# A change to a kernel

A Trainium2 kernel in Tile for eight cores. Each change is traced through the code before it is run; then its result is given, and at the end why.

## The inputs

From the reference program:

~~~python
D_MODEL = 1024
BATCH = 1
SEQ = 1024
DEPTH = 2
A_HEADS = 8
A_HEAD_DIM = 64
A_WIDTH = A_HEADS * A_HEAD_DIM
DILATED_CONFIGS = ((128, 1), (512, 4), (2048, 16))
A_BLOCK = 128
A_SPAN = A_BLOCK * max(d for _, d in DILATED_CONFIGS)
B_WIDTH = 512
B_GROUP = 16
B_GROUPS = B_WIDTH // B_GROUP
B_STATE = 64
AB_WIDTH = A_WIDTH + B_WIDTH
AB_IN = 3 * A_WIDTH + B_WIDTH + AB_WIDTH
C_HEADS = 8
C_DK = 128
C_DV = 128
C_CONV = 4
C_CHUNK = 64
C_WIDTH = C_HEADS * C_DV
QKV_WIDTH = 2 * C_HEADS * C_DK + C_WIDTH
C_IN = QKV_WIDTH + C_WIDTH + 2 * C_HEADS
REL_BUCKETS = 32
REL_MAX_DIST = 2048
N_EVEN = (DEPTH + 1) // 2
N_ODD = DEPTH // 2
EPS = 1e-6
kernel_name = "hybrid_dilated_s5_gdn_block"
~~~

The reference program's inputs, by name, type and shape, before any split over the cores:

~~~text
x: bfloat16 [1, 1024, 1024]
c: bfloat16 [1, 1024]
ada_w: bfloat16 [2, 1024, 3072]
ada_b: bfloat16 [2, 3072]
pre_g: bfloat16 [2, 1024]
post_g: bfloat16 [2, 1024]
rel_bias: bfloat16 [32, 8]
ab_w_in: bfloat16 [1, 1024, 3072]
ab_w_out: bfloat16 [1, 1024, 1024]
s5_a_re: bfloat16 [1, 32, 64]
s5_a_im: bfloat16 [1, 32, 64]
s5_log_dt: bfloat16 [1, 32]
s5_b_re: bfloat16 [1, 32, 64, 16]
s5_b_im: bfloat16 [1, 32, 64, 16]
s5_c_re: bfloat16 [1, 32, 16, 64]
s5_c_im: bfloat16 [1, 32, 16, 64]
s5_d: bfloat16 [1, 512]
s5_glu_w: bfloat16 [1, 512, 512]
s5_glu_b: bfloat16 [1, 512]
gdn_w_in: bfloat16 [1, 1024, 4112]
gdn_conv: bfloat16 [1, 4, 3072]
gdn_a_log: bfloat16 [1, 8]
gdn_dt_bias: bfloat16 [1, 8]
gdn_norm_g: bfloat16 [1, 128]
gdn_w_out: bfloat16 [1, 1024, 1024]
~~~

## The kernel

This version passes the check below. Parts that the changes do not touch are left out, as marked.

~~~python
import math
import numpy as np
import ml_dtypes
import concourse.bass as bass
from concourse import mybir
from concourse.kernels.custom_comms.mesh import tile_mesh_allgather_device, tile_mesh_alltoall_device
RG = [list(range(8))]
BF = mybir.dt.bfloat16
F32 = mybir.dt.float32
FR = mybir.dt.float32r
ALU = mybir.AluOpType
ACTF = mybir.ActivationFunctionType
AX = mybir.AxisListType
EPS = 1e-6
NEG = -1.0e30
MAGIC = 12582912.0
TWOPI = 6.2831850
DBG = None
TAGS = {}
for _i, _names in enumerate((
        ("xa", "wo0", "HTa", "FIN"), ("XTt", "wo1"), ("w1", "Pm0"), ("w2", "Pm1"), ("ws", "Pm2"), ("y2", "Pm3"), ("yi", "Pm4"), ("PP", "Pm5"), ("RO", "Pm6"), ("xo", "ht_own"), ("cb_", "lmk_"), ("bb", "x_"), ("yg", "egl"), ("G4", "qss"), ("sgt", "onesf"), ("mg0", "mg1"), ("mexp", "gg"), ("adw0", "adw1"), ("oh", "ks"), ("W0s", "UW", "gluw"), ("W0", "ZT"),
        ("tmps", "ET"), ("rot", "DG"), ("tv", "DE"), ("tg", "OT"), ("RR", "CD"), ("dr", "Xt"), ("SG", "RT"), ("MT", "AQ"),
        ("MN", "vs"), ("V1", "qT"), ("OY", "kd"), ("RGt", "kw"), ("UVt", "ksT"), ("QF", "qe"), ("KF", "X"),
        ("O4", "AT"), ("VV", "xx_"), ("GG", "og"), ("HT", "RO1"), ("R8", "ST"),
        ("vrow_s", "sgT"), ("xn1", "x2"), ("MNf", "yg4"))):
    for _n in _names:
        TAGS[_n] = "t%d" % _i
ALL8 = ("core_a", "core_b", "hbm")
def input_shard_spec():
    return {
        "ada_w": (None, None, ALL8),
        "ada_b": (None, ALL8),
        "rel_bias": (None, ALL8),
        "s5_a_re": (None, ALL8, None),
        "s5_a_im": (None, ALL8, None),
        "s5_log_dt": (None, ALL8),
        "s5_b_re": (None, ALL8, None, None),
        "s5_b_im": (None, ALL8, None, None),
        "s5_c_re": (None, ALL8, None, None),
        "s5_c_im": (None, ALL8, None, None),
        "s5_d": (None, ALL8),
    }
def _t5_bucket(dist):
    dist = np.maximum(dist, 0)
    max_exact = 16
    large = max_exact + (np.log(np.maximum(dist, 1) / max_exact) / math.log(2048 / max_exact) * 16).astype(np.int32)
    large = np.minimum(large, 31)
    return np.where(dist < max_exact, dist, large).astype(np.int32)
def _consts():
    bf = ml_dtypes.bfloat16
    ident = np.eye(128, dtype=np.float32)
    Fm = np.zeros((128, 8, 112), np.float32)
    for s in range(8):
        for m in range(16):
            Fm[s * 16 + m, s, 48 + m] = 0.5
    Z = np.zeros((128, 4, 240), np.float32)
    for g in range(4):
        for m in range(16):
            Z[g * 16 + m, g, 112 + m] = 1.0
    rep = np.zeros((128, 128), np.float32)
    for s in range(8):
        for m in range(16):
            rep[m, s * 16 + m] = 1.0
    lm = np.zeros((128, 7, 64), np.float32)
    i = np.arange(128)
    for l in range(7):
        b = 1 << l
        cols = np.concatenate([np.arange(s, s + b) for s in range(0, 128, 2 * b)])
        blk_i = i // b
        blk_j = cols // b
        lm[:, l, :] = -((blk_i[:, None] == blk_j[None, :] + 1)).astype(np.float32)
    mT = np.where(i[:, None] <= i[None, :], 0.0, NEG).astype(np.float32)
    cb = np.concatenate([ident, Fm.reshape(128, -1), Z.reshape(128, -1), rep, lm.reshape(128, -1), mT, ident[::-1]], axis=1)
    offs = {}
    o = 0
    for n, w in (("ident", 128), ("F", 896), ("Z", 960), ("rep", 128), ("lm", 448), ("mT", 128), ("J", 128)):
        offs[n] = (o, w)
        o += w
    p = np.arange(128)
    im = (p >= 64).astype(np.float32)
    phV = -0.25 * im
    phG = 0.25 * im
    ph = np.zeros((128, 5, 4, 8), np.float32)
    ll = np.zeros((128, 5, 4, 8), np.float32)
    lV = np.arange(8, dtype=np.float32)
    for n, (base, add, l0) in enumerate([(phV, .25, 0), (phV, 0, 0), (phG, .5, 1), (phG, .25, 1), (phG, 0, 1)]):
        ph[:, n] = (base + add)[:, None, None]
        ll[:, n] = (lV[::-1] if n < 2 else lV + l0)[None, None, :]
    kk = np.broadcast_to(np.arange(128, dtype=np.float32), (128, 128))
    triu = (i[:, None] <= i[None, :]).astype(np.float32)
    cf = np.concatenate([ident, ph.reshape(128, -1), ll.reshape(128, -1), kk, triu], axis=1).astype(np.float32)
    foffs = {}
    o = 0
    for n, w in (("ident", 128), ("ph", 160), ("ll", 160), ("kk", 128), ("triu", 128)):
        foffs[n] = (o, w)
        o += w
    x = np.arange(1152)
    d = x - 127
    dc = np.clip(d, 0, 1023)
    mult = (dc <= 128).astype(int) + ((dc % 4 == 0) & (dc <= 512)).astype(int) + (dc % 16 == 0).astype(int)
    mult = np.where(d < 0, 0, mult)
    oh = np.zeros((34, 2, 1152), np.float32)
    bk = _t5_bucket(dc)
    oh[bk, 0, x] = 1.0
    lnm = np.where(mult > 0, np.log(np.maximum(mult, 1)), NEG).astype(np.float32)
    hi = lnm.astype(bf).astype(np.float32)
    lo = np.where(mult > 0, lnm - hi, 0.0)
    oh[32, 0] = hi
    oh[33, 0] = lo
    idx = np.clip(1023 - x + 127, 0, 1151)
    oh[:, 1] = oh[:, 0][:, idx]
    return cb.astype(bf), offs, cf.astype(bf), foffs, oh.reshape(34, 2304).astype(bf)
def kernel(tc, ins, outs):
    nc = tc.nc
    V, A, G, T, SP = nc.vector, nc.scalar, nc.gpsimd, nc.tensor, nc.sync
    dbg = DBG or (lambda *a: None)
    cbn, co, cfn, fo, ohn = _consts()
    cb_d = nc.inline_tensor(cbn, name="c_bf")
    cf_d = nc.inline_tensor(cfn, name="c_f32")
    oh_d = nc.inline_tensor(ohn, name="c_oh")
    vrow_d = nc.dram_tensor("vrow", [1, 2304], BF)
    import contextlib
    with contextlib.ExitStack() as es:
        sb = es.enter_context(tc.tile_pool(name="sb", bufs=1))
        ps = es.enter_context(tc.tile_pool(name="ps", bufs=4, space=bass.MemoryType.PSUM))
        psb = es.enter_context(tc.tile_pool(name="psb", bufs=2, space=bass.MemoryType.PSUM))
        wk = es.enter_context(tc.tile_pool(name="wk", bufs=2))
        def P1(shape=(128, 512), dt=F32, tag="mm"):
            return ps.tile(list(shape), dt, tag=tag, name="p1")
        def P2(shape=(128, 1024), dt=F32):
            return psb.tile(list(shape), dt, tag="big", name="p2")
        def S(name, shape, dt=BF):
            return sb.tile(list(shape), dt, name=name, tag=TAGS.get(name, name))
        def warm(rhs, n):
            pw = P1([128, 4, 128])
            for _ in range(n):
                mm(pw[:], ident, rhs, start=True, stop=True)
        last_mm = {}
        nosync = mybir.DependencyInfo(mybir.DependencyClass.NoSync, mybir.DependencyReason.DATA)
        def mm(out, lhsT, rhs, **kw):
            m = T.matmul(out, lhsT, rhs, **kw)
            key = out.name
            if key in last_mm:
                tc.add_manual_dep(m.ins, last_mm[key], nosync, reason="psum group order")
            last_mm[key] = m.ins.name
            return m
        def bc(ap, shape):
            return ap.to_broadcast(list(shape))
        def after(d, i):
            tc.add_manual_dep(d.ins, i.ins.name, mybir.DependencyInfo(mybir.DependencyClass.Sync, mybir.DependencyReason.DATA), reason="load order")
        cfb = S("cfb", [128, cfn.shape[1]])
        cT = S("cT", [8, 128])
        rows = S("rows", [64, 128])
        pid = SP.partition_id()
        xo = S("xo", [128, 1024])
        xa = S("xa", [128, 8, 1024])
        A.dma_start(out=cT[:], in_=ins["c"][0].rearrange("(k p) -> k p", p=128))
        A.dma_start(out=cfb[:], in_=cf_d[:, :])
        rb = S("rb", [34, 1])
        oh = S("oh", [34, 2304])
        V.memset(rb[32:34, :], 1.0)
        A.dma_start(out=rows[0:6, :], in_=ins["ada_b"].rearrange("l (j p) -> (l j) p", p=128))
        adw = [S("adw0", [128, 8, 384]), S("adw1", [128, 8, 384])]
        SP.dma_start(out=adw[0][:], in_=ins["ada_w"][0].rearrange("(k p) n -> p k n", p=128))
        SP.dma_start(out=xo[:], in_=ins["x"][0, bass.ds(pid * 128, 128), :])
        A.dma_start(out=rb[0:32, :], in_=ins["rel_bias"][:, :])
        A.dma_start(out=oh[:], in_=oh_d[:, :])
        A.dma_start(out=rows[6:22, :], in_=ins["pre_g"].rearrange("l (k p) -> (l k) p", p=128))
        A.dma_start(out=rows[22:38, :], in_=ins["post_g"].rearrange("l (k p) -> (l k) p", p=128))
        A.dma_start(out=rows[38:39, :], in_=ins["gdn_norm_g"][:, :])
        W0 = S("W0", [128, 8, 6, 64])
        w_in = ins["ab_w_in"][0].rearrange("(k p) n -> p k n", p=128)
        for j, base in enumerate((0, 512, 1536, 1024, 2048, 2560)):
            SP.dma_start(out=W0[:, :, j, :], in_=w_in[:, :, bass.ds(pid * 64 + base, 64)])
        s5a = S("s5a", [4, 2, 2, 64])
        s5c = S("s5c", [64, 2, 2, 64])
        s5b = S("s5b", [128, 2, 4, 16])
        ldt = S("ldt", [128, 4])
        s5d = S("s5d", [4, 16])
        cb = S("cb", [128, cbn.shape[1]])
        glb = S("glb", [4, 128])
        def loads2(i):
            def L(eng, o, i_, dep=True):
                d = eng.dma_start(out=o, in_=i_)
                if dep:
                    after(d, i)
            for r in range(8):
                L(SP, xa[:, r, :], ins["x"][0, 128 * r:128 * r + 128, :], r >= 2)
            L(A, ldt[:], ins["s5_log_dt"][0:1, :].to_broadcast([128, 4]))
            for c, na in enumerate(("s5_a_re", "s5_a_im")):
                L(A, s5a[:, c], ins[na][0].unsqueeze(1).to_broadcast([4, 2, 64]))
            for c, na in enumerate(("s5_b_re", "s5_b_im")):
                for h in range(2):
                    L(SP, s5b[64 * h:64 * h + 64, c], ins[na][0].rearrange("g p m -> p g m"))
            for c, na in enumerate(("s5_c_re", "s5_c_im")):
                L(SP, s5c[:, c], ins[na][0].rearrange("g m p -> (g m) p").unsqueeze(1).to_broadcast([64, 2, 64]))
            L(SP, cb[:], cb_d[:, :])
            L(SP, s5d[:], ins["s5_d"][0].rearrange("(g m) -> g m", m=16))
            L(SP, glb[:], ins["s5_glu_b"][0].rearrange("(k p) -> k p", p=128))
        def cbs(n):
            o, w = co[n]
            return cb[:, o:o + w]
        def cfs(n):
            o, w = fo[n]
            return cf[:, o:o + w]
        ident = cfb[:, 0:128]
        cf = S("cf", [128, cfn.shape[1]], F32)
        ones = S("ones", [128, 128])
        V.memset(ones[:], 1.0)
        nh = S("nh", [128, 16], F32)
        V.memset(nh[:], -0.5)
        def rsq(out, ss, n, scale, eps):
            t = wk.tile([128, 16], F32, name="rsq_t")
            V.tensor_scalar(t[:, 0:n], ss, scale, eps, ALU.mult, ALU.add)
            G.tensor_tensor(out, t[:, 0:n], nh[:, 0:n], ALU.pow)
        QF = S("QF", [128, 1024], FR)
        KF = S("KF", [128, 1024], FR)
        V.tensor_scalar(QF[64:128, :], bc(ones[64:128, 0:1], [64, 1024]), 0.0, None, ALU.mult)
        V.tensor_scalar(KF[64:128, :], bc(ident[64:128, 64:65], [64, 1024]), 1.0, None, ALU.mult)
        st = S("st", [128, 16], F32)
        G.tensor_copy(cf[:], cfb[:])
        sq = wk.tile([128, 1024], BF, name="junk")
        A.activation(sq[:], xo[:], ACTF.Square, accum_out=st[:, 0:1])
        rsq(st[:, 1:2], st[:, 0:1], 1, 1.0 / 1024, EPS)
        pc = P1([128, 8], BF)
        T.transpose(pc[:], cT[:], ident[0:8, 0:8])
        cth = S("cth", [128, 8], F32)
        A.activation(cth[:], pc[:], ACTF.Tanh, scale=0.5)
        ch = S("ch", [128, 8], F32)
# ... lines 230 to 236 left out
        def ada(l):
# ... lines 238 to 246 left out
            mg = S("mg%d" % l, [128, 8, 4], F32)
            tile_mesh_allgather_device(tc, mg[:], mo[:], "R p f -> S p R f", replica_groups=RG)
            md = S("md%d" % l, [128, 8, 3], F32)
            V.tensor_copy(md[:], mg[:, :, 0:3])
# ... lines 251 to 254 left out
            V.tensor_tensor(gp[:], mf[:, 16:24], cols[:, 22 + 8 * l:30 + 8 * l], ALU.mult)
            return mf, gs, gp, mg
        mf0, gs0, gp0, mg0 = ada(0)
        def bcast_gp(l, gp):
            gpb = S("gpb%d" % l, [128, 8, 128])
            dg = S("dg", [128, 8, 128])
            G.tensor_tensor(dg[:], bc(ident.unsqueeze(1), [128, 8, 128]), bc(gp[:].unsqueeze(2), [128, 8, 128]), ALU.mult)
            for h in range(2):
                pb = P1()
                mm(pb[:], ones[:], dg[:, 4 * h:4 * h + 4, :].rearrange("p k d -> p (k d)"), start=True, stop=True)
                A.copy(gpb[:, 4 * h:4 * h + 4, :].rearrange("p k d -> p (k d)"), pb[:])
            return gpb
        vrow = S("vrow_s", [1, 2304])
        for j0 in range(0, 2304, 512):
# ... lines 269 to 271 left out
            A.copy(vrow[:, j0:j1], pv[:, 0:j1 - j0])
        SP.dma_start(out=vrow_d[:, :], in_=vrow[:])
        MT = S("MT", [128, 1024])
        MN = S("MN", [128, 1024])
        vt = vrow_d[:, :]
        MNf = S("MNf", [128, 1024])
        SP.dma_start(out=MT[:], in_=bass.AP(vt.tensor, 0, [[1, 128], [1, 1024]]))
        SP.dma_start(out=MNf[:], in_=bass.AP(vt.tensor, 1152, [[1, 128], [1, 1024]]))
        XT = S("XTt", [128, 8, 1024])
        def x_tr(r):
            pt = P1([128, 8, 128], BF)
            for k in range(8):
                T.transpose(pt[:, k, :], xa[:, r, 128 * k:128 * k + 128], ident)
            if r != 7:
                A.copy(XT[:, :, 128 * r:128 * r + 128], pt[:])
            else:
                V.tensor_copy(XT[:, :, 128 * r:128 * r + 128], pt[:])
        for r in range(4):
            x_tr(r)
        W0s = S("W0s", [128, 8, 512])
        for k in range(8):
            V.tensor_scalar(W0s[:, k, 0:128], W0[:, k, 0:2, :].rearrange("p a b -> p (a b)"), gs0[:, k:k + 1], None, ALU.mult)
            E_ = G if k < 4 else V
# ... lines 295 to 311 left out
        RR = S("RR", [128, 1024], F32)
# ... lines 313 to 317 left out
        SG = S("SG", [128, 1024])
        qf = [None]
        def proj(h, c):
            pz = P1()
            steps = [(128 * c, k) for k in range(8)] + ([(384, k) for k in range(8)] if c == 0 else [])
            for i_, (co_, k) in enumerate(steps):
                mm(pz[:], W0s[:, k, co_:co_ + 128], XT[:, k, 512 * h:512 * h + 512],
                         start=(i_ == 0), stop=(i_ == len(steps) - 1))
            hs = slice(512 * h, 512 * h + 512)
            zr = wk.tile([128, 512], F32, name="zr")
# ... lines 328 to 333 left out
            else:
                th = wk.tile([128, 512], F32, name="th")
# ... lines 336 to 340 left out
        x_tr(5)
        pa = P1([128, 2, 4], BF)
        for c in range(2):
            T.transpose(pa[:, c, :], s5a[:, c].rearrange("g h p -> g (h p)"), ident[0:4, 0:4])
        av = S("av", [128, 2, 4], F32)
        V.tensor_copy(av[:], pa[:])
        are, aim = av[:, 0, :], av[:, 1, :]
        pcc = P1([128, 2, 64], BF)
# ... lines 349 to 352 left out
        CC = S("CC", [128, 4, 16])
# ... lines 354 to 362 left out
        def reduce_turns(t, tmp, E=V):
            E.tensor_scalar(tmp, t, MAGIC, MAGIC, ALU.add, ALU.subtract)
            E.tensor_tensor(t, t, tmp, ALU.subtract)
# ... lines 366 to 396 left out
        A.activation(an, an, ACTF.Sin, scale=TWOPI)
        A.activation(c1f, c1f, ACTF.Sin, scale=TWOPI)
# ... lines 399 to 434 left out
        VV = S("VV", [128, 4, 15, 16])
        G.memset(VV[:], 0.0)
        tv = S("tv", [128, 2, 4, 8, 16], F32)
        GG = S("GG", [128, 2, 4, 8, 16])
# ... lines 439 to 457 left out
        gluw = S("gluw", [128, 4, 512])
        after(SP.dma_start(out=gluw[:], in_=ins["s5_glu_w"][0].rearrange("(k p) n -> p k n", p=128)), qf_i)
        wo0 = S("wo0", [128, 8, 1024])
        after(SP.dma_start(out=wo0[:], in_=ins["ab_w_out"][0].rearrange("(k p) n -> p k n", p=128)), qf_i)
        after(SP.dma_start(out=adw[1][:], in_=ins["ada_w"][1].rearrange("(k p) n -> p k n", p=128)), qf_i)
        W1 = S("W1", [128, 8, 512])
        w_in1 = ins["gdn_w_in"][0].rearrange("(k p) n -> p k n", p=128)
        for j in range(4):
            after(SP.dma_start(out=W1[:, :, 128 * j:128 * j + 128], in_=w_in1[:, :, bass.ds(pid * 128 + 1024 * j, 128)]), qf_i)
        Wba = S("Wba", [128, 8, 16])
        after(SP.dma_start(out=Wba[:], in_=w_in1[:, :, 4096:4112]), qf_i)
        cvr = S("cvr", [4, 3, 128])
        after(SP.dma_start(out=cvr[:], in_=ins["gdn_conv"][0].rearrange("t (w c) -> t w c", w=3)[:, :, bass.ds(pid * 128, 128)]), qf_i)
        alg = S("alg", [128, 2, 8])
        after(SP.dma_start(out=alg[:, 0], in_=ins["gdn_a_log"][0:1, :].to_broadcast([128, 8])), qf_i)
        after(SP.dma_start(out=alg[:, 1], in_=ins["gdn_dt_bias"][0:1, :].to_broadcast([128, 8])), qf_i)
        flip = cbs("J")
        for h in range(2):
# ... lines 476 to 484 left out
        OY = S("OY", [128, 8, 128])
# ... lines 486 to 491 left out
        U = S("U", [128, 4, 128])
        A.copy(U[:], pU[:])
        mxs = S("mxs", [128, 8], F32)
        def maxima(qb):
# ... lines 496 to 500 left out
            junk = wk.tile([128, 1024], BF, name="junk")
# ... lines 502 to 521 left out
        TT = S("TT", [128, 4, 128])
        A.copy(TT[:].rearrange("p g c -> p (g c)"), pTT[:].rearrange("p g t m -> p (g t m)"))
        DD = S("DD", [128, 4, 128])
# ... lines 525 to 528 left out
        HT = S("HT", [128, 2, 4, 128])
# ... lines 530 to 546 left out
        PP = S("PP", [128, 2, 4, 129])
# ... lines 548 to 550 left out
        def scores(qb):
            p2 = P2([128, 8, 128])
            for j0 in range(0, qb + 1, 4):
                j1 = min(qb + 1, j0 + 4)
                mm(p2[:, j0:j1, :], flip, MT[:, 128 * j0:128 * j1].rearrange("p (a b) -> p a b", b=128), start=True, stop=False)
                for dl in range(j0, j1):
                    kb = qb - dl
                    mm(p2[:, dl, :], KF[:, 128 * kb:128 * kb + 128], QF[:, 128 * qb:128 * qb + 128], start=False, stop=(dl == j1 - 1))
            PT = wk.tile([128, 8, 128], BF, name="PT")
            A.activation(PT[:, 0:qb + 1, :], p2[:, 0:qb + 1, :], ACTF.Exp)
            return PT
        def attend(hb):
            pO = ps.tile([128, 4, 65], F32, tag="mm", name="pO")
            def pv(qq, PT):
                qb = 4 * hb + qq
                for dl in range(qb + 1):
                    mm(pO[:, qq, :], PT[:, dl, :], V1[:, qb - dl, :], start=(dl == 0), stop=(dl == qb))
            PTs = scores(4 * hb)
            for qq in range(4):
                nxt = scores(4 * hb + qq + 1) if qq < 3 else None
                pv(qq, PTs)
                PTs = nxt
            rden = wk.tile([128, 4, 1], F32, name="rden")
            V.reciprocal(rden[:], pO[:, :, 64:65])
            On = wk.tile([128, 4, 64], BF, name="On")
# ... lines 576 to 587 left out
        CD = S("CD", [128, 12, 128])
# ... lines 589 to 592 left out
        RGt = S("RGt", [128, 8, 128])
        tile_mesh_alltoall_device(tc, RGt[:], SG[:].rearrange("p (j t) -> p j t", j=8), replica_groups=RG)
        pY = P1([128, 4, 128])
        for g in range(4):
# ... lines 597 to 611 left out
        for h in range(2):
# ... lines 613 to 617 left out
            if h:
                A.copy(oyv, pO[64:128].rearrange("p s k -> p k s"))
            else:
                V.tensor_copy(oyv, pO[64:128].rearrange("p s k -> p k s"))
        attend(1)
# ... lines 623 to 627 left out
        RO = S("RO", [128, 8, 128])
        tile_mesh_alltoall_device(tc, RO[:], OY[:], replica_groups=RG)
        warm(gpb0[:, 0:4, :], 8)
        wo1 = S("wo1", [128, 8, 1024])
        SP.dma_start(out=wo1[:], in_=ins["gdn_w_out"][0].rearrange("(k p) n -> p k n", p=128))
        def post_mm(py, O, w, ks, last):
            for h in range(2):
                for k in ks:
                    mm(py[:, 512 * h:512 * h + 512], O[:, k, :], w[:, k, 512 * h:512 * h + 512], start=(k == 0), stop=(k == last))
# ... lines 637 to 661 left out
        def post(py, gpb, xres, xnew, sqs=None):
            ssp = wk.tile([128, 2], F32, name="ssp")
            jk = wk.tile([128, 512], BF, name="jk")
            for h in range(2):
                A.activation(jk[:], py[:, 512 * h:512 * h + 512], ACTF.Square, accum_out=ssp[:, h:h + 1])
            sst = wk.tile([128, 2], F32, name="sst")
            V.tensor_scalar(sst[:, 0:1], ssp[:, 0:1], ssp[:, 1:2], 1.0 / 1024, ALU.add, ALU.mult)
            V.tensor_scalar(sst[:, 0:1], sst[:, 0:1], EPS, None, ALU.add)
            G.tensor_tensor(sst[:, 1:2], sst[:, 0:1], nh[:, 0:1], ALU.pow)
            for h in range(2):
                hs = slice(512 * h, 512 * h + 512)
                tm = wk.tile([128, 512], F32, name="tm")
                V.scalar_tensor_tensor(tm[:], py[:, hs], sst[:, 1:2], gpb[:].rearrange("p k d -> p (k d)")[:, hs], ALU.mult, ALU.mult)
                V.tensor_tensor(xnew[:, hs], tm[:], xres[:, hs], ALU.add)
                if sqs is not None:
                    jq = wk.tile([128, 512], BF, name="jk")
                    A.activation(jq[:], xnew[:, hs], ACTF.Square, accum_out=sqs[:, h:h + 1])
# ... lines 679 to 691 left out
        QT = S("QT", [128, 8, 6], F32)
        QS = S("QS", [128, 8, 6], F32)
        for h in (1, 0):
# ... lines 695 to 697 left out
            for k_ in range(4):
                k = 4 * h + k_
                if k % 2:
                    V.tensor_scalar(ht_own[:, k, :], pt1[:, k_, :], gs1[:, k:k + 1], mf1[:, k:k + 1], ALU.mult, ALU.add)
                else:
                    A.activation(ht_own[:, k, :], pt1[:, k_, :], ACTF.Identity, scale=gs1[:, k:k + 1], bias=mf1[:, k:k + 1])
        onesf = S("onesf", [128, 128], F32)
# ... lines 705 to 729 left out
        A.activation(QS[:, :, 4], pgc[:, 1, :], ACTF.Exp)
        with tc.collective(replica_groups=RG, shared_outs=[HTa[:], QT[:]], sems=3) as cc_:
            for i, h in enumerate((1, 0)):
                cc_.remote_dma_broadcast_einops(HTa[:, h].rearrange("p r k t -> p r (k t)"), ht_own[:, 4 * h:4 * h + 4, :].rearrange("p k t -> p (k t)"),
                                                remote_sem=cc_.sems[i], repeat="R p f -> S p R f")
            cc_.remote_dma_broadcast_einops(QT[:], QS[:], remote_sem=cc_.sems[2], rearrange="R P S F -> S P R F")
            for i, h in enumerate((1, 0)):
                cc_.wait_inc(cc_.sems[i], 16, acquire=[HTa[:, h]])
            cc_.wait_inc(cc_.sems[2], 16, acquire=[QT[:]])
        ZT = S("ZT", [128, 3, 1027])
        G.memset(ZT[:, :, 0:3], 0.0)
# ... lines 741 to 745 left out
        X = S("X", [128, 8, 128])
# ... lines 747 to 750 left out
        DG = S("DG", [128, 8, 128], F32)
        DE = S("DE", [128, 8, 128], FR)
        G.tensor_tensor(DG[:], cfi, bc(QT[:, :, 1:2], [128, 8, 128]), ALU.mult)
        G.tensor_tensor(DE[:], cfi, bc(QT[:, :, 3:4], [128, 8, 128]), ALU.mult)
        def gemm(pz, w, h, kk=(4, 5, 6, 7, 0, 1, 2, 3)):
            for k in kk:
                mm(pz.rearrange("p (r t) -> p r t", r=4), W1[:, k, 128 * w:128 * w + 128], HTa[:, k // 4, 4 * h:4 * h + 4, k % 4, :],
                   start=(k == 4), stop=(k == 3))
        def zt_copy(w, h, pz, e):
            dst = ZT[:, w, 3 + 512 * h:3 + 512 * h + 512]
            if e is A:
                A.copy(dst, pz)
            else:
                V.tensor_copy(dst, pz)
        def zt(w, h, e):
            pz = P1()
            gemm(pz[:], w, h)
            zt_copy(w, h, pz[:], e)
        pkq = [P2(), P2()]
        def kq_part(i, h, kk):
            gemm(pkq[i][:, 512 * h:512 * h + 512], 1 - i, h, kk)
        def kq_copy(i, h, e):
            zt_copy(1 - i, h, pkq[i][:, 512 * h:512 * h + 512], e)
        def conv_nat(w, hb):
            pcn = P1([128, 4, 128])
            for q in range(4):
                for t in range(4):
                    o = 128 * (4 * hb + q) + t
                    mm(pcn[:, q, :], ZT[:, w, o:o + 128], CD[:, 4 * w + t, :], start=(t == 0), stop=(t == 3))
            return pcn[:].rearrange("p q d -> p (q d)")
        def conv_tr(w, h):
            pcn = P1()
            for t in range(4):
                o = 512 * h + t
                mm(pcn[:], CD[:, 4 * w + t, :], ZT[:, w, o:o + 512], start=(t == 0), stop=(t == 3))
            return pcn[:]
        def silu2(out, p):
            th = wk.tile([128, 512], F32, name="th")
            A.activation(th[:], p, ACTF.Tanh, scale=0.5)
            V.scalar_tensor_tensor(out, th[:], 1.0, p, ALU.add, ALU.mult)
# ... lines 791 to 797 left out
        ET = S("ET", [128, 8, 128], F32)
        RT = S("RT", [128, 8, 128])
        AQ = S("AQ", [128, 8, 128])
# ... lines 801 to 809 left out
        def k_half(hb):
            cs_ = slice(4 * hb, 4 * hb + 4)
            p = conv_nat(1, hb)
            silu2(ks[:, cs_, :].rearrange("p c d -> p (c d)"), p)
        def k_norm(hb):
            cs_ = slice(4 * hb, 4 * hb + 4)
            pk = P1([128, 4, 128], BF)
            for q in range(4):
                c = 4 * hb + q
                jj = wk.tile([128, 128], BF, name="jj")
                A.activation(jj[:], ks[:, c, :], ACTF.Square, accum_out=kss[:, c:c + 1])
                T.transpose(pk[:, q, :], ks[:, c, :], ident)
            V.tensor_copy(ksT[:, cs_, :], pk[:])
            rsq(rn[:, cs_], kss[:, cs_], 4, 1.0, 4 * EPS)
            V.tensor_tensor(bn[:, cs_], rn[:, cs_], beta[:, cs_], ALU.mult)
            V.tensor_tensor(rnb2[:, cs_], rn[:, cs_], bn[:, cs_], ALU.mult)
        def decay(hb):
            pe_ = P1([128, 4, 128])
            pf_ = pe_[:].rearrange("p q d -> p (q d)")
            mm(pf_, onesf[:], DG[:, 4 * hb:4 * hb + 4, :].rearrange("p q d -> p (q d)"), start=True, stop=False)
            mm(pe_[:], ident, bc(cbs("mT").unsqueeze(1), [128, 4, 128]), start=False, stop=True)
            for q in range(4):
                c = 4 * hb + q
                A.activation(ET[:, c, :], pe_[:, q, :], ACTF.Exp, bias=QT[:, c, 5:6])
        def rt_half(hb):
            p_ = P1([128, 4, 128])
            for q in range(4):
                c = 4 * hb + q
                mm(p_[:, q, :], ksT[:, c, :], ksT[:, c, :], start=True, stop=True)
            for q in range(4):
                c = 4 * hb + q
                V.scalar_tensor_tensor(RT[:, c, :], p_[:, q, :], rnb2[:, c:c + 1], ET[:, c, :], ALU.mult, ALU.mult)
        def q_half(h):
            silu2(qT[:, 512 * h:512 * h + 512], conv_tr(0, h))
        pss_ = []
        def q_norm(h):
            if h == 0:
                pss_.append(P2([128, 8, 16]))
            q2 = wk.tile([128, 512], BF, name="jk")
            G.tensor_tensor(q2[:], qT[:, 512 * h:512 * h + 512], qT[:, 512 * h:512 * h + 512], ALU.mult)
            for q in range(4):
                mm(pss_[0][:, 4 * h + q, 0:1], q2[:, 128 * q:128 * q + 128], ones[:, 0:1], start=True, stop=True)
            if h == 1:
                rsq(rnq[:], pss_[0][:, :, 0], 8, 1.0, 4 * EPS)
                V.tensor_scalar(rnq[:], rnq[:], 128.0 ** -0.5, None, ALU.mult)
        def aq_half(hb):
            p_ = P1([128, 4, 128])
            for q in range(4):
                c = 4 * hb + q
                mm(p_[:, q, :], ksT[:, c, :], qT[:, 128 * c:128 * c + 128], start=True, stop=True)
            for q in range(4):
                c = 4 * hb + q
                V.scalar_tensor_tensor(AQ[:, c, :], p_[:, q, :], rn[:, c:c + 1], ET[:, c, :], ALU.mult, ALU.mult)
        def qe_half(h):
            pg_ = P1()
            hs = slice(512 * h, 512 * h + 512)
            mm(pg_[:], onr[:], DE[:, 4 * h:4 * h + 4, :].rearrange("p q d -> p (q d)"), start=True, stop=True)
            V.tensor_tensor(qe[:, hs], pg_[:], qT[:, hs], ALU.mult)
        def v_half(h):
            silu2(vs[:, 4 * h:4 * h + 4, :].rearrange("p c d -> p (c d)"), conv_nat(2, h))
            for q in range(4):
                c = 4 * h + q
                G.tensor_scalar(vs[:, c, :], vs[:, c, :], irn[:, c:c + 1], None, ALU.mult)
        def kdw(h):
            cs_ = slice(4 * h, 4 * h + 4)
            V.tensor_tensor(kdn[:, cs_], rn[:, cs_], QT[:, cs_, 2], ALU.mult)
            V.reciprocal(irn[:, cs_], rn[:, cs_])
            V.tensor_scalar(irn[:, cs_], irn[:, cs_], 0.5, None, ALU.mult)
            for q in range(4):
                c = 4 * h + q
                V.tensor_scalar(kd[:, c, :], ks[:, c, :], kdn[:, c:c + 1], None, ALU.mult)
                A.activation(kw[:, c, :], ks[:, c, :], ACTF.Copy, scale=QT[:, c, 3:4])
        lmv = cbs("lm").rearrange("p (l c) -> p l c", l=7)
        def level(l, gq):
            b = 1 << l
            nb = 64 // b
            Pm = Pms[l]
            def cv(t, par, cs_):
                return t[:, cs_, :].rearrange("p c (n two b) -> p c n two b", two=2, b=b)[:, :, :, par, :]
            def cv2(t, par, cs_):
                return t[:, cs_, :].rearrange("p c (n two b) -> p (c n) two b", two=2, b=b)[:, :, par, :]
            mk4 = bc(lmv[:, l, :].rearrange("p (n b) -> p n b", b=b).unsqueeze(1), [128, 4, nb, b])
            cs_ = slice(4 * gq, 4 * gq + 4)
            pp = P1([128, 4, 64])
            for q in range(4):
                c = 4 * gq + q
                mm(pp[:, q, :].rearrange("p (n b) -> p n b", b=b), RT[:, c, :], cv(X, 0, slice(c, c + 1))[:, 0], start=True, stop=True)
            V.tensor_tensor(cv(Pm, 0, cs_), pp[:].rearrange("p q (n b) -> p q n b", b=b), mk4, ALU.mult)
            px = P1([128, 2, 4, 64])
            for q in range(4):
                c = 4 * gq + q
                v2 = px[:, 1, q, :].rearrange("p (n b) -> p n b", b=b)
                mm(v2, ident, cv(Xt, 1, slice(c, c + 1))[:, 0], start=True, stop=False)
                mm(v2, Pm[:, c, :], cv(Xt, 1, slice(c, c + 1))[:, 0], start=False, stop=True)
                if l < 6:
                    v1 = px[:, 0, q, :].rearrange("p (n b) -> p n b", b=b)
                    mm(v1, Xt[:, c, :], cv(Pm, 0, slice(c, c + 1))[:, 0], start=True, stop=True)
            if l < 6:
                V.tensor_tensor(cv2(X, 0, cs_), px[:, 0].rearrange("p q (n b) -> p (q n) b", b=b), cv2(X, 0, cs_), ALU.add)
            A.copy(cv2(Xt, 1, cs_), px[:, 1].rearrange("p q (n b) -> p (q n) b", b=b))
        for i in range(2):
            for h in range(2):
                kq_part(i, h, range(4, 8))
        kq_part(0, 0, range(0, 4))
        kq_copy(0, 0, V)
        kq_part(0, 1, range(0, 4))
        kq_copy(0, 1, A)
        k_half(0)
        decay(0)
        kq_part(1, 0, range(0, 4))
        kq_copy(1, 0, V)
        k_norm(0)
        k_half(1)
        rt_half(0)
        decay(1)
        kq_part(1, 1, range(0, 4))
        kq_copy(1, 1, A)
        k_norm(1)
        fill = [lambda: q_half(0), lambda: (q_half(1), kdw(0)), lambda: zt(2, 0, A), lambda: (aq_half(0), q_norm(0)), lambda: kdw(1),
                lambda: zt(2, 1, A), lambda: aq_half(1), lambda: q_norm(1),
                lambda: v_half(0), lambda: v_half(1), lambda: qe_half(0), lambda: qe_half(1)]
        level(0, 0)
        rt_half(1)
        level(0, 1)
        fill.pop(0)()
        for l in range(1, 7):
            for gq in range(2):
                level(l, gq)
                if fill:
                    fill.pop(0)()
        UW = S("UW", [128, 8, 2, 128])
        AT = S("AT", [128, 8, 128])
        QW = S("QW", [128, 8, 128])
        ST = S("ST", [128, 8, 128])
        G.memset(ST[:, 0, :], 0.0)
        oss = S("oss", [128, 8], F32)
        orn = S("orn", [128, 8], F32)
        rq2 = S("rq2", [128, 8], F32)
        og = S("og", [128, 8, 128])
        OT = S("OT", [128, 8, 128])
        po = P2([128, 8, 128])
        V.tensor_tensor(rq2[:], rnq[:], rnq[:], ALU.mult)
        V.tensor_scalar(rq2[:], rq2[:], 1.0 / 128, None, ALU.mult)
        V.tensor_scalar(rnq[:], rnq[:], 0.5, None, ALU.mult)
        def uw(c):
            pu = P1([128, 2, 128])
            mm(pu[:, 0, :], Xt[:, c, :], vs[:, c, :], start=True, stop=True)
            mm(pu[:, 1, :], Xt[:, c, :], kw[:, c, :], start=True, stop=True)
            A.activation(UW[:, c], pu[:], ACTF.Copy, scale=bn[:, c:c + 1])
        def trans(c):
            pa_ = P1([128, 2, 128])
            mm(pa_[:, 0, :], UW[:, c, 1, :], kd[:, c, :], start=True, stop=True)
            mm(pa_[:, 1, :], UW[:, c, 1, :], AQ[:, c, :], start=True, stop=True)
            V.scalar_tensor_tensor(AT[:, c, :], cfs("ident"), QT[:, c, 4:5], pa_[:, 0, :], ALU.mult, ALU.subtract)
            V.tensor_tensor(QW[:, c, :], qe[:, 128 * c:128 * c + 128], pa_[:, 1, :], ALU.subtract)
        def step(c):
            p_ = P1([128, 128])
            mm(p_[:], kd[:, c, :], UW[:, c, 0, :], start=True, stop=False)
            mm(p_[:], AT[:, c, :], ST[:, c, :], start=False, stop=True)
            V.tensor_copy(ST[:, c + 1, :], p_[:])
        def output(c):
            mm(po[:, c, :], AQ[:, c, :], UW[:, c, 0, :], start=True, stop=False)
            mm(po[:, c, :], QW[:, c, :], ST[:, c, :], start=False, stop=True)
            jo = wk.tile([128, 128], BF, name="jj")
            A.activation(jo[:], po[:, c, :], ACTF.Square, accum_out=oss[:, c:c + 1])
        def out_norm(cs_):
            V.tensor_tensor(oss[:, cs_], oss[:, cs_], rq2[:, cs_], ALU.mult)
            rsq(orn[:, cs_], oss[:, cs_], cs_.stop - cs_.start, 1.0, EPS)
            V.tensor_tensor(orn[:, cs_], orn[:, cs_], rnq[:, cs_], ALU.mult)
        def out_scale(c):
            if c % 2:
                A.activation(og[:, c, :], po[:, c, :], ACTF.Copy, scale=orn[:, c:c + 1])
            else:
                V.tensor_scalar(og[:, c, :], po[:, c, :], orn[:, c:c + 1], None, ALU.mult)
        def out_tr(h):
            cs_ = slice(4 * h, 4 * h + 4)
            pt_ = P1([128, 4, 128], BF)
            for q in range(4):
                T.transpose(pt_[:, q, :], og[:, 4 * h + q, :], ident)
            V.scalar_tensor_tensor(OT[:, cs_, :].rearrange("p c d -> p (c d)"), pt_[:].rearrange("p c d -> p (c d)"), cols[:, 38:39],
                                   sgT[:, 512 * h:512 * h + 512], ALU.mult, ALU.mult)
        def uw(c):
            pu = P1([128, 2, 128])
            mm(pu[:, 0, :], Xt[:, c, :], vs[:, c, :], start=True, stop=True)
            mm(pu[:, 1, :], Xt[:, c, :], kw[:, c, :], start=True, stop=True)
            A.activation(UW[:, c], pu[:], ACTF.Copy, scale=bn[:, c:c + 1])
        def trans(c):
            pa_ = P1([128, 2, 128])
            mm(pa_[:, 0, :], UW[:, c, 1, :], kd[:, c, :], start=True, stop=True)
            mm(pa_[:, 1, :], UW[:, c, 1, :], AQ[:, c, :], start=True, stop=True)
            V.scalar_tensor_tensor(AT[:, c, :], cfs("ident"), QT[:, c, 4:5], pa_[:, 0, :], ALU.mult, ALU.subtract)
            V.tensor_tensor(QW[:, c, :], qe[:, 128 * c:128 * c + 128], pa_[:, 1, :], ALU.subtract)
        def step(c):
            p_ = P1([128, 128])
            mm(p_[:], kd[:, c, :], UW[:, c, 0, :], start=True, stop=False)
            mm(p_[:], AT[:, c, :], ST[:, c, :], start=False, stop=True)
            V.tensor_copy(ST[:, c + 1, :], p_[:])
        def output(c):
            mm(po[:, c, :], AQ[:, c, :], UW[:, c, 0, :], start=True, stop=False)
            mm(po[:, c, :], QW[:, c, :], ST[:, c, :], start=False, stop=True)
            jo = wk.tile([128, 128], BF, name="jj")
            A.activation(jo[:], po[:, c, :], ACTF.Square, accum_out=oss[:, c:c + 1])
        def finish_half(h):
            cs_ = slice(4 * h, 4 * h + 4)
            V.tensor_tensor(oss[:, cs_], oss[:, cs_], rq2[:, cs_], ALU.mult)
            rsq(orn[:, cs_], oss[:, cs_], 4, 1.0, EPS)
            V.tensor_tensor(orn[:, cs_], orn[:, cs_], rnq[:, cs_], ALU.mult)
            pt_ = P1([128, 4, 128], BF)
            for q in range(4):
                c = 4 * h + q
                if q % 2:
                    A.activation(og[:, c, :], po[:, c, :], ACTF.Copy, scale=orn[:, c:c + 1])
                else:
                    V.tensor_scalar(og[:, c, :], po[:, c, :], orn[:, c:c + 1], None, ALU.mult)
            for q in range(4):
                T.transpose(pt_[:, q, :], og[:, 4 * h + q, :], ident)
            V.scalar_tensor_tensor(OT[:, cs_, :].rearrange("p c d -> p (c d)"), pt_[:].rearrange("p c d -> p (c d)"), cols[:, 38:39],
                                   sgT[:, 512 * h:512 * h + 512], ALU.mult, ALU.mult)
        pg4 = P2()
        def gate(c):
            h, k0 = c // 2, 4 * (c % 2)
            for k in range(k0, k0 + 4):
                mm(pg4[:, 512 * h:512 * h + 512].rearrange("p (r t) -> p r t", r=4), W1[:, k, 384:512], HTa[:, k // 4, 4 * h:4 * h + 4, k % 4, :],
                   start=(k == 0), stop=(k == 7))
            if k0:
                silu2(sgT[:, 512 * h:512 * h + 512], pg4[:, 512 * h:512 * h + 512])
        uw(0)
        uw(1)
        trans(0)
        for c in range(8):
            if c < 6:
                uw(c + 2)
            if c < 7:
                trans(c + 1)
                step(c)
            if c < 4:
                gate(c)
            output(c)
            if c == 4:
                out_norm(slice(0, 4))
            if c == 6:
                out_norm(slice(4, 6))
                for q in range(4):
                    out_scale(q)
        out_tr(0)
        out_norm(slice(6, 8))
        out_scale(4)
        out_scale(5)
        warm(OT[:, 0:4, :], 5)
        out_scale(6)
        out_scale(7)
        out_tr(1)
        warm(OT[:, 0:4, :], 6)
        RO1 = S("RO1", [128, 8, 128])
        tile_mesh_alltoall_device(tc, RO1[:], OT[:], replica_groups=RG)
        x2 = S("x2", [128, 1024])
        py1 = P2()
        post_mm(py1, RO1, wo1, range(8), 7)
        post(py1, gpb1, x1, x2)
        FIN = S("FIN", [128, 8, 1024])
        tile_mesh_allgather_device(tc, FIN[:], x2[:], "R p f -> S p R f", replica_groups=RG)
        SP.dma_start(out=outs[0][0].rearrange("(r p) d -> p r d", p=128), in_=FIN[:])
~~~

## The check

Each version is built for the chip and then run in the instruction-level simulator with its race detector on. The run must end, and the outputs must be finite and agree with the reference within bounds. A version can fail by a data race, a semaphore race, a deadlock, NaN or inf, wrong values, a read of memory that it has not written, or a refusal by the build. The simulator fills memory that was never written with NaN and refuses most reads of bytes that still belong to an earlier tile. Tile gives a tile its slot at its first write; tiles of one tag take their slots in the order in which the code first writes them, while other ready work may be reordered; a deadlock over slots is found when the kernel is built. The race detector takes semaphore waits and drains, with what follows from them, as order. Queue order serves between TensorE's matmuls and transposes, except in the row-tile case below; on another engine it does not order a compute instruction's write after an earlier compute instruction's read, whatever the distance. It also counts as data races, when nothing orders them, two engines on one PSUM bank and 32-partition quadrant, reads included; two matmuls from different row tiles of one tiling mode into one bank and quadrant; and two Pool instructions in which different Q7 cores both read or both write the same 16 partitions, the cores being counted from each operand's start partition. A wait on an engine's compute instruction covers its earlier compute instructions. Most reads of SBUF or PSUM bytes last written under another tensor's name are refused, padding included.

## Change 1, to the kernel above

~~~diff
--- before.py
+++ after.py
@@ -26,6 +26,7 @@
     for _n in _names:
         TAGS[_n] = "t%d" % _i
 ALL8 = ("core_a", "core_b", "hbm")
+from concourse.libnrt import TRN2_NUM_CORES_PER_NODE, PhysicalAddress, get_dma_mask_from_physical, logical_to_physical_core_id
 def input_shard_spec():
     return {
         "ada_w": (None, None, ALL8),
@@ -1067,5 +1068,22 @@
         post_mm(py1, RO1, wo1, range(8), 7)
         post(py1, gpb1, x1, x2)
         FIN = S("FIN", [128, 8, 1024])
-        tile_mesh_allgather_device(tc, FIN[:], x2[:], "R p f -> S p R f", replica_groups=RG)
-        SP.dma_start(out=outs[0][0].rearrange("(r p) d -> p r d", p=128), in_=FIN[:])
+        node = TRN2_NUM_CORES_PER_NODE
+        out_v = outs[0][0].rearrange("(r p) d -> p r d", p=128)
+        with tc.collective(replica_groups=RG, shared_outs=[FIN[:]], sems=1) as cf:
+            for arm in tc.SwitchCoreId([mybir.EngineType.Pool, mybir.EngineType.SP]):
+                r = arm.logical % 8
+                def phys(q):
+                    return logical_to_physical_core_id(arm.logical - r + q, arm.node_id_4) % node
+                def mask_to(a, b):
+                    return get_dma_mask_from_physical(a, b)
+                if r:
+                    pa = PhysicalAddress.from_phys(phys(0), node_id=arm.node_id_4)
+                    cf.remote_dma(FIN[:, r, :], x2[:], remote_sem=cf.sems[0], pid=pa.pnc, routing_id=pa.rid,
+                                  dma_engine_mask=mask_to(phys(r), phys(0)))
+                else:
+                    cf.wait_entry_barrier(synchronizes=[FIN[:]])
+                    n_in = sum(bin(mask_to(phys(q), phys(0))).count("1") for q in range(1, 8))
+                    cf.wait_inc(cf.sems[0], n_in, acquire=[FIN[:]])
+                    SP.dma_start(out=out_v[:, 0, :], in_=x2[:])
+                    SP.dma_start(out=out_v[:, 1:8, :], in_=FIN[:, 1:8, :])
~~~

### Trace

1. The diff, hunk by hunk.
- Hunk 1 imports `TRN2_NUM_CORES_PER_NODE`, `PhysicalAddress`, `get_dma_mask_from_physical` and `logical_to_physical_core_id`.
- Hunk 2 removes the final all-gather into `FIN` and the output DMA that every core ran. It adds a collective with `shared_outs=[FIN[:]]` and `sems=1`, and a per-core switch over Pool and SP. Seven arms send `x2` into `FIN[:, r, :]`. One arm waits and issues two SP DMAs to `outs[0]`.
- Python names rebound: `cf`, `r`, `pa`. Pool tags: `FIN` (t0, shared with `xa`, `wo0`, `HTa`) and `x2` (shared with `xn1`). No PSUM is touched.

2. Does `as cf` break the constants? `cfs` is a closure over `cf`: `return cf[:, o:o + w]`. The printed calls are `cfs("ident")` inside `trans`, and `trans(c + 1)` last runs at c = 6, well before the tail. `cfi` was made earlier as an access pattern. After the rebinding only `cf.remote_dma`, `cf.wait_entry_barrier`, `cf.wait_inc` and `cf.sems` are used, and all are meant for the collective. `pa` held the PSUM tile for the S5 transposes, and its data went to `av` by `V.tensor_copy(av[:], pa[:])`. The new names do no harm.

3. Does `r` bind late in `phys`? `phys` and `mask_to` are defined anew in each arm and called in that same arm, while `r = arm.logical % 8` still holds. The body of the loop is traced once per arm.

4. Shapes and dtypes. `FIN` is BF `[128, 8, 1024]`, so `FIN[:, r, :]` is `[128, 1024]`, equal to `x2`, also BF. `out_v[:, 0, :]` is `[128, 1024]`, and `out_v[:, 1:8, :]` against `FIN[:, 1:8, :]` is `[128, 7, 1024]`. The removed DMA moved BF `FIN` to the same output from SP, so the dtype without a cast stays as it was. The Trainium skill's DMA page allows a cast only from GpSimd, and none is asked for here. SBUF partitions lie in dim 0 of every operand.

5. Which rows land where? The row view is `(r p) d -> p r d`, and core r holds rows 128r to 128r+127 because `xo` was loaded at `pid * 128`. Core 1 sends to slice 1, core 4 to slice 4, core 7 to slice 7. Core 0's rows go straight from `x2` to `out_v[:, 0, :]`. Slices 0 to 7 are each written once, and the two output DMAs touch disjoint DRAM bytes.

6. Is `FIN[:, 0, :]` read unwritten? Nobody writes slice 0. The only read of `FIN` is `FIN[:, 1:8, :]`, whose seven slices come from the seven senders under the name `FIN`. The gap in slice 0 is never read.

7. Do addresses agree? In arm r, `phys(0)` is the core of logical index `arm.logical - r + 0`, the group's first. For logical 0: r = 0, `phys(q)` is core q. For logical 3: r = 3, `phys(3)` is itself and `phys(0)` is core 0. For logical 7: `phys(7)` and `phys(0)`. A logical index of 11 would give r = 3 and base 8, again its own group. `pid=pa.pnc` and `routing_id=pa.rid` address that same core 0.

8. Does the wait match the increments? Sender r uses `mask_to(phys(r), phys(0))`. The receiver sums the bit counts of `mask_to(phys(q), phys(0))` for q = 1..7, the same function with the same source and destination. So whatever a mask's width is, each sender's term appears once. As a cross-check, the passing broadcast waits for 16 from eight senders, which agrees with two engines' increments per sender; seven such senders would give 14. The departure from 16 need not be a matter of seven senders instead of eight alone: `n_in` also follows each mask's width, which is not printed.

9. Could a partial count pass early? The skill's DMA page warns that a semaphore shared by DMAs in flight can reach an intermediate threshold through another DMA's increments. Here `n_in` is the total of all increments, with one DMA per sender, so it is reached only when each engine of each sender has posted its last increment. Within this collective, `cf.sems[0]` serves nothing else. The warning does not bite.

10. Can a peer overwrite core 0's `HTa` while it is still read? `FIN` takes the t0 slot after `HTa`, whose last readers are the gemms and `gate(c)` for c = 0..3. `FIN` is in `shared_outs`, which puts those reads before the collective's entry, and core 0 runs `cf.wait_entry_barrier(synchronizes=[FIN[:]])`. The senders have no explicit barrier line. The passing `HTa` collective likewise sends with no explicit barrier, on a slot formerly `wo0`, so its sends take the entry order from the collective; whether plain `remote_dma` does the same is in the builder and not printed. No printed line shows an unordered write.

11. Core 0's arm: `cf.wait_inc(cf.sems[0], n_in, acquire=[FIN[:]])`, then the SP DMA out of `FIN`. `acquire` gives Tile the write on which the SP read depends. The `x2` DMA depends on the two `V.tensor_tensor(xnew[:, hs], ...)` writes of `post`. Pool and SP are both in the switch list, and SP issues the DMAs.

12. Could it hang? Cores 1 to 7 wait for no data; core 0 waits at `cf.wait_entry_barrier` and for their sends. Each sender's `x2` follows from `RO1`, and all eight cores take part in that earlier all-to-all. There is no wait cycle. No crossbar transpose appears in the printed tail beside these remote writes, so the skill's hang condition is not met there.

13. What do cores 1 to 7 leave in `outs`? Formerly each core wrote all 1024 rows. Now only the arm with r = 0 writes `outs[0]`. If the check takes the output of every core, seven copies stay unwritten, which reads as NaN; if it takes core 0's copy, the result is complete. The printed `input_shard_spec` covers inputs only, and no printed line says how a replicated output is collected. This is the main open risk and no proof of failure.

14. Weighing. Values, slices, counts and the order of reads close on printed lines. The remaining doubts are the collection of outputs from cores 1 to 7 (finding NaN there) and the barrier inside `remote_dma`. The riskiest new access is the SP read of `FIN[:, 1:8, :]`, closed by `cf.wait_inc(cf.sems[0], n_in, acquire=[FIN[:]])` with the full sum. The forecast is a pass, with moderate confidence.

Verdict before the run: it passes the check (chance of passing: 62 in 100).

### Result

The version passed the check.

## Why change 1 passed

A near version read memory that it had not written, or went out of bounds:

~~~text
concourse.bass_interp.WorkerFailure: Worker process crashed during simulation: 2 (exit code 1), 3 (exit code 1), 5 (exit code 1), 8 (exit code 1)
Worker 2 raised RuntimeError: Attempt to read data for sbuf tensor FIN_2123 (id: 241) accessed memory that's potentially conflicting with
- HTa_1176 (line 134, id: 157)
(The other workers' errors are in this exception's `raised`, and on stderr.)
~~~

From that version to this one:

~~~diff
--- before.py
+++ after.py
@@ -1070,6 +1070,7 @@
         FIN = S("FIN", [128, 8, 1024])
         node = TRN2_NUM_CORES_PER_NODE
+        out_v = outs[0][0].rearrange("(r p) d -> p r d", p=128)
         with tc.collective(replica_groups=RG, shared_outs=[FIN[:]], sems=1) as cf:
-            for arm in tc.SwitchCoreId([mybir.EngineType.Pool]):
+            for arm in tc.SwitchCoreId([mybir.EngineType.Pool, mybir.EngineType.SP]):
                 r = arm.logical % 8
                 def phys(q):
@@ -1085,5 +1086,4 @@
                     n_in = sum(bin(mask_to(phys(q), phys(0))).count("1") for q in range(1, 8))
                     cf.wait_inc(cf.sems[0], n_in, acquire=[FIN[:]])
-        out_v = outs[0][0].rearrange("(r p) d -> p r d", p=128)
-        A.dma_start(out=out_v[:, 0, :], in_=x2[:])
-        SP.dma_start(out=out_v[:, 1:8, :], in_=FIN[:, 1:8, :])
+                    SP.dma_start(out=out_v[:, 0, :], in_=x2[:])
+                    SP.dma_start(out=out_v[:, 1:8, :], in_=FIN[:, 1:8, :])
~~~

Only core 0 receives anything. An arm with `r` nonzero runs `cf.remote_dma(FIN[:, r, :], x2[:], ...)` towards `phys(0)`, so the `FIN` of cores 1 to 7 is never filled. The easiest break is therefore a read of `FIN` on one of those cores. Here `SP.dma_start(out=out_v[:, 1:8, :], in_=FIN[:, 1:8, :])` stands in the `else` arm, beside `cf.wait_inc(cf.sems[0], n_in, acquire=[FIN[:]])`. Only the receiver reads, and it reads only the seven slices that the seven senders push.

Here `wait_inc` itself executes nothing. It makes the later read of `FIN` in that arm wait for the arm's full count, the sum over `q` = 1 to 7. Slice 0 goes out from `x2`.

The near version placed the same read after the switch, so every core ran it. The message refuses a read of `FIN_2123` over bytes of `HTa_1176`. `FIN` and `HTa` share a tag, and on a sender the slot still holds `HTa`. Workers 2, 3, 5 and 8 are named. That they are sending cores is likely; the message does not map workers to cores. `SP` in the switch list belongs to the same move, since the arm now issues SP DMAs.

The rule, from the check and the message: most reads of SBUF or PSUM bytes last written under another tensor's name are refused.

The trace in hindsight. Step 11 with step 6 decided it: the read of `FIN` is in core 0's arm and covers only slices 1 to 7. Neither step asked what the read would find on a sender, which is what the near version met. The recount agrees: seven senders, seven slices read, 14 if each mask has two bits. The pass settles step 13's doubt for this check: outputs left unwritten on cores 1 to 7 do no harm. It also shows that the simulator reported no race for step 10's senders. Step 10 left the entry order of `remote_dma` to the builder, and step 2 said that `cfi` was made earlier as an access pattern, though the line that makes it is left out; no printed line shows either. The result shown is the simulator's; no run on a chip is shown.

To carry over. When an all-gather is replaced by sends to one core, check that every read of the receive buffer sits in the receiver's arm and covers only the slices that the senders write, or else covers only bytes that the reading core itself has last written under the buffer's name. On the other cores the slot still holds the earlier tile.
